# A change to a kernel

A Trainium2 kernel in Tile. Each change is traced through the code before it is run; then its result is given, and at the end why.

## The inputs

From the reference program:

~~~python
D_MODEL = 1024
BATCH = 1
SEQ = 1024
DEPTH = 2
N_Q_A = 8
N_KV_A = 2
HEAD_DIM_A = 64
W_A = N_Q_A * HEAD_DIM_A
W_KV_A = N_KV_A * HEAD_DIM_A
WINDOW = 128
BLOCK = 128
N_HEADS_B = 4
HEAD_DIM_B = 128
W_B = N_HEADS_B * HEAD_DIM_B
N_HEADS_C = 4
DK_C = 128
DV_C = 256
WK_C = N_HEADS_C * DK_C
WV_C = N_HEADS_C * DV_C
GATE_RANK = 16
GATE_TEMP = 16.0
N_MEM = 256
N_HEADS_M = 4
HEAD_DIM_M = 128
W_M = N_HEADS_M * HEAD_DIM_M
CHUNK = 16
EPS = 1e-6
MASK_VALUE = -1e30
MIN_GATE = 1e-30
N_EVEN = (DEPTH + 1) // 2
N_ODD = DEPTH // 2
EVEN_SIZES = (W_A, W_KV_A, W_KV_A, W_A, W_B, W_B, W_B, W_B, W_B, W_M, W_M)
ODD_SIZES = (WK_C, WK_C, WV_C, WV_C, GATE_RANK, GATE_RANK, W_M, W_M)
EVEN_IN = sum(EVEN_SIZES)
ODD_IN = sum(ODD_SIZES)
MIX_EVEN = W_A + W_B + W_M
MIX_ODD = WV_C + W_M
kernel_name = "hybrid_bidir_swa_hgrn2_gla_mem"
_drawn_inputs = setup_inputs
def setup_inputs(seed: int = 0) -> dict:
    key = jax.random.key(seed)
    ks = jax.random.split(key, 18)
    nrm = lambda k, shape, scale: jax.random.normal(k, shape, jnp.float32) * scale
    return {
        "x": nrm(ks[0], (BATCH, SEQ, D_MODEL), 1.0),
        "mem": nrm(ks[1], (BATCH, N_MEM, D_MODEL), 1.0),
        "norm_even": 1.0 + nrm(ks[2], (N_EVEN, D_MODEL), 0.02),
        "w_in_even": nrm(ks[3], (N_EVEN, D_MODEL, EVEN_IN), D_MODEL ** -0.5),
        "sink": nrm(ks[4], (N_EVEN, N_Q_A), 0.5),
        "lb_param": nrm(ks[5], (N_EVEN, 2, W_B), 0.5),
        "hgrn_norm": 1.0 + nrm(ks[6], (N_EVEN, W_B), 0.02),
        "w_out_even": nrm(ks[7], (N_EVEN, MIX_EVEN, D_MODEL), MIX_EVEN ** -0.5),
        "norm_odd": 1.0 + nrm(ks[8], (N_ODD, D_MODEL), 0.02),
        "w_in_odd": nrm(ks[9], (N_ODD, D_MODEL, ODD_IN), D_MODEL ** -0.5),
        "w_gate_up": nrm(ks[10], (N_ODD, 2, GATE_RANK, WK_C), GATE_RANK ** -0.5),
        "b_gate": nrm(ks[11], (N_ODD, 2, WK_C), 0.1),
        "gla_norm": 1.0 + nrm(ks[12], (N_ODD, WV_C), 0.02),
        "w_out_odd": nrm(ks[13], (N_ODD, MIX_ODD, D_MODEL), MIX_ODD ** -0.5),
        "mem_norm": 1.0 + nrm(ks[14], (D_MODEL,), 0.02),
        "w_mem_kv": nrm(ks[15], (DEPTH, D_MODEL, 2 * W_M), D_MODEL ** -0.5),
        "final_norm": 1.0 + nrm(ks[16], (D_MODEL,), 0.02),
    }
def setup_inputs(seed=0):
    import zlib
    import numpy as np
    out = dict(_drawn_inputs(seed))
    spreads = {}
    factors = {'norm_even': 4.539,
     'sink': 8.0,
     'hgrn_norm': 6.768,
     'norm_odd': 3.461,
     'b_gate': 3.184,
     'gla_norm': 6.894,
     'mem_norm': 8.0,
     'final_norm': 2.858}
    for name, (base, spread) in spreads.items():
        noise = np.random.default_rng([zlib.crc32(name.encode()), seed]).standard_normal(out[name].shape)
        drawn = base * np.exp(spread * noise) if base else spread * noise
        out[name] = __import__('jax').numpy.asarray(drawn.astype(out[name].dtype))
    for name, factor in factors.items():
        out[name] = (out[name] * factor).astype(out[name].dtype)
    return out
~~~

## The kernel

This version passes the check below.

~~~python
import math
from contextlib import ExitStack
import concourse.bass as bass
import concourse.tile as tile
from concourse import mybir
from concourse.masks import make_identity
from concourse._compat import with_exitstack
F32 = mybir.dt.float32
F32R = mybir.dt.float32r
I32 = mybir.dt.int32
AF = mybir.ActivationFunctionType
ALU = mybir.AluOpType
AX = mybir.AxisListType
PSUM = bass.MemoryType.PSUM
P = 128
D = 1024
SEQ = 1024
NT = SEQ // P
KT = D // P
EPS = 1e-6
NMEM = 256
WARM = 12
MASK = -1e30
def sub(a, off, dims):
    return bass.AP(tensor=a.tensor, offset=a.offset + off, ap=[a.ap[0]] + [list(d) for d in dims])
def f32(a):
    return a.bitcast(F32)
@with_exitstack
def tile_kernel(ctx, tc, x, mem, norm_even, w_in_even, sink, lb_param, hgrn_norm, w_out_even,
                norm_odd, w_in_odd, w_gate_up, b_gate, gla_norm, w_out_odd,
                mem_norm, w_mem_kv, final_norm, out):
    nc = tc.nc
    x, mem, out = x[0], mem[0], out[0]
    w_in = [w_in_even[0], w_in_odd[0]]
    w_out = [w_out_even[0], w_out_odd[0]]
    cp = ctx.enter_context(tc.tile_pool(name="cp", bufs=1))
    sb = ctx.enter_context(tc.tile_pool(name="sb", bufs=1))
    pp = ctx.enter_context(tc.tile_pool(name="pp", bufs=1, space=PSUM))
    dp = ctx.enter_context(tc.tile_pool(name="dp", bufs=1, space=bass.MemoryType.DRAM))
    BUFS = dict(hT=4, wr=2, wh=3, wl=3, big=2, t8=3, i4=4, s4=4, ms=3, xi=2, t2=3, sf=4, sm=7, sm5=2, tsm=2)
    PTAG = dict(mm="mm", lv="lv", at="at", so="so", u="lv", kt="at")
    PBUFS = dict(mm=2, lv=2, at=2, so=2)
    n_ = [0]
    def st(shape, tag, dt=F32):
        n_[0] += 1
        return sb.tile(shape, dt, tag=tag, name=f"{tag}_{n_[0]}", bufs=BUFS[tag])
    def pt(tag, shape=(P, 512)):
        n_[0] += 1
        tag = PTAG[tag]
        return pp.tile(list(shape), F32, tag=tag, name=f"p{tag}_{n_[0]}", bufs=PBUFS[tag])
    ident = cp.tile([P, P], F32, name="ident", tag="ident")
    make_identity(nc, ident)
    NV = 52
    V_NE, V_NO, V_MN, V_HN, V_GN, V_LB, V_BG = 0, 8, 16, 24, 28, 36, 44
    vec = cp.tile([P, NV], F32, name="vec", tag="vec")
    def vectors():
        vrow = st([NV, P], "t2")
        for off, src, n in ((V_MN, mem_norm, 8), (V_NE, norm_even[0], 8), (V_NO, norm_odd[0], 8),
                            (V_HN, hgrn_norm[0], 4), (V_GN, gla_norm[0], 8)):
            load(vrow[off:off + n, :], src.rearrange("(a p) -> a p", p=P))
        load(vrow[V_LB:V_LB + 8, :], lb_param[0].rearrange("d (a p) -> (d a) p", p=P))
        load(vrow[V_BG:V_BG + 8, :], b_gate[0].rearrange("d (a p) -> (d a) p", p=P))
        for _ in range(WARM):
            nc.tensor.matmul(pt("mm")[:, :P], ident, ident, start=True, stop=True)
        vps = pt("so", (P, NV))
        nc.tensor.transpose(vps, vrow, ident[:NV, :NV])
        nc.vector.tensor_copy(vec, vps)
    lbv = vec[:, V_LB:V_LB + 8]
    lbt = cp.tile([P, 4, 8], F32, name="lbt", tag="lbt")
    lbx, lbe, lblo, lb1 = (lbt[:, i, :] for i in range(4))
    def lower_bound():
        nc.vector.tensor_tensor(lbx, lbv, lbv, ALU.max)
        nc.vector.tensor_tensor(lbx, lbv, lbx, ALU.subtract)
        nc.scalar.activation(lbe, lbx, AF.Exp)
        nc.vector.reciprocal(lbx, lbe)
        nc.vector.tensor_tensor(lbe, lbe, lbx, ALU.mult)
        nc.vector.tensor_tensor(lblo, lbe, lbe, ALU.subtract)
        nc.vector.tensor_scalar(lb1, lblo, -1.0, 1.0, ALU.mult, ALU.add)
    mi = cp.tile([P, 2, 32], I32, name="mi", tag="mi")
    masks = {w: cp.tile([P, 32], I32, name=f"mask{w}", tag=f"mask{w}") for w in (16, 8, 4, 2, 1)}
    def make_masks():
        nc.gpsimd.iota(mi[:, 0, :], pattern=[[0, 32]], base=0, channel_multiplier=1)
        nc.gpsimd.iota(mi[:, 1, :], pattern=[[1, 32]], base=0, channel_multiplier=0)
        nc.vector.tensor_tensor(mi[:, 0, :], mi[:, 0, :], mi[:, 1, :], ALU.bitwise_xor)
        nc.vector.tensor_scalar(mi[:, 0, :], mi[:, 0, :], 31, None, ALU.bitwise_and)
        for w in (16, 8, 4, 2, 1):
            m = masks[w]
            if w < 16:
                nc.vector.tensor_scalar(mi[:, 1, :], mi[:, 0, :], float(w), None, ALU.is_ge)
                nc.vector.tensor_scalar(m, mi[:, 0, :], float(2 * w), None, ALU.is_lt)
                nc.vector.tensor_tensor(m, m, mi[:, 1, :], ALU.mult)
            else:
                nc.vector.tensor_scalar(m, mi[:, 0, :], float(w), None, ALU.is_lt)
    nsl = cp.tile([P, 8], F32, name="nsl", tag="nsl")
    skr = cp.tile([P, 8], F32, name="skr", tag="skr")
    sks = cp.tile([P, 8], F32, name="sks", tag="sks")
    def head_constants():
        nc.gpsimd.dma_start(skr, sink[0:1, :].to_broadcast([P, 8]) if hasattr(sink, "to_broadcast") else sink[0].partition_broadcast(P))
        for h in range(8):
            nc.gpsimd.memset(nsl[:, h:h + 1], -(2.0 ** -(h + 1)))
            nc.vector.tensor_scalar(sks[:, h:h + 1], skr[:, h:h + 1], 2.0 ** (h + 1), None, ALU.mult)
    def rsqrt(ss, n, scale):
        w = st([P, 3, 8], "sm")
        a, y, t = (w[:, i, :n] for i in range(3))
        nc.vector.tensor_scalar(a, ss, scale, EPS, ALU.mult, ALU.add)
        ti = t.bitcast(I32)
        nc.vector.tensor_scalar(ti, a.bitcast(I32), 1, None, ALU.logical_shift_right)
        nc.vector.tensor_scalar(y.bitcast(I32), ti, -1, 0x5F3759DF, ALU.mult, ALU.add)
        if n == 1:
            nc.vector.tensor_scalar(a, a, -0.5, None, ALU.mult)
        for _ in range(3):
            if n == 1:
                nc.vector.scalar_tensor_tensor(t, y, a, y, ALU.mult, ALU.mult)
                nc.vector.scalar_tensor_tensor(y, t, 1.5, y, ALU.add, ALU.mult)
                continue
            nc.vector.tensor_tensor(t, y, y, ALU.mult)
            nc.vector.scalar_tensor_tensor(t, t, -0.5, a, ALU.mult, ALU.mult)
            nc.vector.scalar_tensor_tensor(y, t, 1.5, y, ALU.add, ALU.mult)
        return y
    def load(dst, src):
        return tc.keep_in_program_order(nc.sync.dma_start(dst, src))
    def half(th):
        return slice(th * 512, th * 512 + 512)
    def split_w(raw, hi, lo):
        k = raw.shape[1] // 2
        for i in range(2):
            ks = slice(i * k, i * k + k)
            nc.scalar.copy(hi[:, ks], raw[:, ks])
            nc.vector.tensor_tensor(lo[:, ks], raw[:, ks], f32(hi[:, ks]), ALU.subtract)
    def load_fm(w, cols):
        n = sum(c[1] for c in cols)
        raw = st([P, KT, n], "wr")
        o = 0
        for c0, m in cols:
            load(raw[:, :, o:o + m], w[:, c0:c0 + m].rearrange("(k p) c -> p k c", p=P))
            o += m
        hi, lo = st([P, KT, n], "wh", F32R), st([P, KT, n], "wl", F32R)
        split_w(raw, hi, lo)
        return hi, lo, n
    def load_tm(w, c0, n=256):
        r = []
        for kh in range(2):
            raw = st([P, KT // 2, n], "wr")
            load(raw, w[kh * 512:kh * 512 + 512, c0:c0 + n].rearrange("(k p) c -> p k c", p=P))
            hi, lo = st([P, KT // 2, n], "wh", F32R), st([P, KT // 2, n], "wl", F32R)
            split_w(raw, hi, lo)
            r.append((hi, lo))
        return r
    def mm3(ps, items):
        last = len(items) - 1
        for i, (ah, al, bh, bl) in enumerate(items):
            nc.tensor.matmul(ps, ah, bh, start=(i == 0), stop=False)
            nc.tensor.matmul(ps, ah, bl, start=False, stop=False)
            nc.tensor.matmul(ps, al, bh, start=False, stop=(i == last))
    class Unit:
        def __init__(self, load, run):
            self.load, self.run = load, run
    def then(run):
        return Unit(None, run)
    def proj_fm(w, cols, hT, cb, parts=False):
        box = []
        def run(ths):
            hi, lo, n = box[0]
            for th in ths:
                hh, hl = hT[th]
                ps = pt("mm")[:n, :hh.shape[-1]]
                mm3(ps, [(hi[:, k, :], lo[:, k, :], hh[:, k, :], hl[:, k, :]) for k in range(KT)])
                with tc.high_priority():
                    cb(th, ps)
        def ld():
            box.append(load_fm(w, cols))
        if parts:
            return Unit(ld, lambda: run([0])), then(lambda: run([1]))
        return Unit(ld, lambda: run(range(len(hT))))
    def proj_tm(w, c0, hT, cb, n=256, nt=NT):
        box = []
        def run(t0):
            r = box[0]
            for t in range(t0, min(t0 + 4, nt)):
                ps = pt("mm")[:, :n]
                hh, hl = hT[t // 4]
                ts = slice((t % 4) * P, (t % 4) * P + P)
                mm3(ps, [(hh[:, k, ts], hl[:, k, ts], r[k // 4][0][:, k % 4, :], r[k // 4][1][:, k % 4, :])
                         for k in range(KT)])
                with tc.high_priority():
                    cb(t, ps)
        yield Unit(lambda: box.append(load_tm(w, c0, n)), lambda: run(0))
        if nt > 4:
            yield then(lambda: run(4))
    def norm_T(tiles, gv, hh, hl):
        n = len(tiles)
        ss = st([P, 8], "sm")
        xn = []
        for i, xt in enumerate(tiles):
            if i % 2 == 0:
                x2 = st([P, 2, D], "t8")
            xn.append(x2[:, i % 2, :])
            nc.scalar.activation(xn[i], xt, AF.Square, accum_out=ss[:, i:i + 1])
        with tc.high_priority():
            y = rsqrt(ss[:, :n], n, 1.0 / D)
            for i, xt in enumerate(tiles):
                nc.vector.tensor_scalar(xn[i], xt, y[:, i:i + 1], None, ALU.mult)
        for k in range(KT):
            ps = pt("so")
            for i in range(n):
                nc.tensor.transpose(ps[:, i * P:(i + 1) * P], xn[i][:, k * P:(k + 1) * P], ident)
            pv = ps[:, :n * P]
            g = vec[:, gv + k:gv + k + 1]
            with tc.high_priority():
                nc.scalar.activation(hh[:, k, :], pv, AF.Identity, scale=g)
                nc.vector.scalar_tensor_tensor(hl[:, k, :], pv, g, f32(hh[:, k, :]), ALU.mult, ALU.subtract)
    def new_hT(l):
        return [tuple(st([P, KT, 512], "hT", F32R) for i in range(2)) for th in range(2)]
    N = SEQ
    def scan(X, f, q, cq, kf, kb, ksum, V, dv, done):
        KF, QB, QF, KB = range(4)
        kf(X[:, KF, :])
        kb(X[:, KB, :])
        for s, d in ((QF, 0), (QB, 1)):
            if cq == 1.0:
                nc.vector.tensor_tensor(X[:, s, :], q, f[:, d, :], ALU.mult)
            else:
                nc.vector.scalar_tensor_tensor(X[:, s, :], q, cq, f[:, d, :], ALU.mult, ALU.mult)
        Xa = X[:, 0, :]
        acc = {}
        lv = pt("lv", (P, 256))
        ks = ksum()
        for c in range(NT):
            for r in range(4):
                o = c * P + r * 32
                nc.tensor.matmul(lv[r * 32:r * 32 + 32, c * 32:c * 32 + 32], ks[:, o:o + 32], q[:, o:o + 32],
                                 start=True, stop=True)
        acc = st([P, 256], "sf")
        nc.scalar.copy(acc, lv)
        yield
        T, m = f[:, 0, :], 1
        tt = 1024
        ats = None
        AT = None
        while m < 128:
            nb = N // (2 * m)
            if m <= 16:
                kh = st([P, N], "s4")
                nc.scalar.copy(kh.rearrange("p (b h j) -> p b h j", h=2, j=m),
                               sub(Xa, 0, [[2 * m, nb], [3 * N + m, 2], [1, m]]))
                if m < 16:
                    lv = pt("lv", (P, 256))
                else:
                    ats = [pt("at") for _ in range(2)]
                for c in range(NT):
                    for r in range(4):
                        o = c * P + r * 32
                        if m < 16:
                            dst = lv[r * 32:r * 32 + 32, c * 32:c * 32 + 32]
                        else:
                            a0 = (c % 4) * P + r * 32
                            dst = ats[c // 4][r * 32:r * 32 + 32, a0:a0 + 32]
                        nc.tensor.matmul(dst, kh[:, o:o + 32],
                                         sub(Xa, QB * N + o, [[2 * m, 16 // m], [N + m, 2], [1, m]]),
                                         start=True, stop=True)
                if m < 16:
                    nc.vector.copy_predicated(acc.rearrange("p (c j) -> p c j", j=32),
                                              masks[m][:].unsqueeze(1).to_broadcast([P, NT, 32]),
                                              lv.rearrange("p (c j) -> p c j", j=32))
            else:
                for c in range(NT):
                    for r in range(4):
                        o = c * P + r * 32
                        left = r % 2 == 0 if m == 32 else r < 2
                        if m == 32:
                            t0 = (r + 1) * 32 if left else (r - 1) * 32
                        else:
                            t0 = 64 if left else 0
                        a0 = (c % 4) * P + t0
                        ksl, qsl = (KF, QF) if left else (KB, QB)
                        nc.tensor.matmul(ats[c // 4][r * 32:r * 32 + 32, a0:a0 + m], X[:, ksl, o:o + 32],
                                         X[:, qsl, c * P + t0:c * P + t0 + m], start=True, stop=True)
            for s0, xo, to in ((0, 0, 1), (2, m, 0)):
                for d in range(2):
                    xv = sub(Xa, (s0 + d) * N + xo, [[2 * m, nb], [1, m]])
                    tv = sub(T, to + d * tt, [[2, nb], [0, m]])
                    nc.vector.tensor_tensor(xv, xv, tv, ALU.mult)
            T2 = st([P, 2, nb], "s4" if nb > 256 else ("t2" if nb > 128 else ("sf" if nb > 64 else "tsm")))
            nc.vector.tensor_tensor(T2, sub(T, 0, [[tt, 2], [2, nb]]), sub(T, 1, [[tt, 2], [2, nb]]), ALU.mult)
            T, tt = T2[:, 0, :], nb
            m *= 2
            yield
        AT = st([P, NT, P], "s4")
        for i in range(2):
            nc.scalar.copy(AT[:, 4 * i:4 * i + 4, :].rearrange("p c t -> p (c t)"), ats[i])
        for r in range(4):
            rs = slice(r * 32, r * 32 + 32)
            nc.vector.copy_predicated(AT[rs, :, rs], masks[16][rs, :].unsqueeze(1).to_broadcast([32, NT, 32]),
                                      acc[rs, :].rearrange("p (c j) -> p c j", j=32))
        yield
        def keysT(sl, g):
            ps = pt("kt")
            for i in range(4):
                c = 4 * g + i
                nc.tensor.transpose(ps[:, i * P:(i + 1) * P], X[:, sl, c * P:(c + 1) * P], ident)
            kT = st([P, 4, P], "t2")
            nc.scalar.copy(kT.rearrange("p c t -> p (c t)"), ps)
            return kT
        nsb = 1024 // dv
        SB = [st([P, nsb, dv], "s4") for _ in range(NT // nsb)]
        def Sb(c):
            return SB[c // nsb][:, c % nsb, :]
        kT = None
        for c in range(NT - 1, 0, -1):
            if c % 4 == 3:
                kT = keysT(KB, c // 4)
            u = pt("u")
            nc.tensor.matmul(u[:, :dv], kT[:, c % 4, :], V(c), start=True, stop=True)
            if c == NT - 1:
                nc.vector.tensor_copy(Sb(c - 1), u[:, :dv])
            else:
                nc.vector.scalar_tensor_tensor(Sb(c - 1), Sb(c), T2[:, 1, c:c + 1], u[:, :dv],
                                               ALU.mult, ALU.add)
        yield
        Sf = None
        no = 512 // dv
        kT = None
        late = []
        for c in range(NT):
            g, i = c // 4, c % 4
            if i == 0:
                kT = keysT(KF, g)
            if c % no == 0:
                ob = st([P, no, dv], "t2")
                ss = st([P, 8], "sm")
            cs = slice(c * P, (c + 1) * P)
            po = pt("so")
            ops = [(AT[:, c, :], V(c))]
            if c > 0:
                ops.append((X[:, QF, cs], Sf))
            if c < NT - 1:
                ops.append((X[:, QB, cs], Sb(c)))
            for j, (a, b) in enumerate(ops):
                nc.tensor.matmul(po[:, :dv], a, b, start=(j == 0), stop=(j == len(ops) - 1))
            if c < NT - 1:
                u = pt("u")
                nc.tensor.matmul(u[:, :dv], kT[:, i, :], V(c), start=True, stop=True)
                S2 = st([P, dv], "sf")
                if c == 0:
                    nc.vector.tensor_copy(S2, u[:, :dv])
                else:
                    nc.vector.scalar_tensor_tensor(S2, Sf, T2[:, 0, c:c + 1], u[:, :dv], ALU.mult, ALU.add)
                Sf = S2
            oi = c % no
            nc.scalar.activation(ob[:, oi, :], po[:, :dv], AF.Square, accum_out=ss[:, oi:oi + 1])
            nc.scalar.copy(ob[:, oi, :], po[:, :dv])
            if late and c % no == 0:
                late.pop()()
            if oi == no - 1:
                y = rsqrt(ss[:, :no], no, 1.0 / dv)
                for n in range(no):
                    nc.vector.tensor_scalar(ob[:, n, :], ob[:, n, :], y[:, n:n + 1], None, ALU.mult)
                def out_T(ob=ob, c=c):
                    for j in range(dv // P):
                        ps = pt("kt", (P, no * P))
                        for n in range(no):
                            nc.tensor.transpose(ps[:, n * P:(n + 1) * P], ob[:, n, j * P:(j + 1) * P], ident)
                        done(j, slice((c + 1 - no) * P, (c + 1) * P), ps)
                late.append(out_T)
            if c % 2 == 1:
                yield
        late.pop()()
    def mem_norm_T():
        tiles = []
        for i in range(2):
            mt = st([P, D], "i4")
            load(mt, mem[i * P:(i + 1) * P, :])
            tiles.append(mt)
        vectors()
        mT = st([P, 2, KT, NMEM], "big", F32R)
        norm_T(tiles, V_MN, mT[:, 0], mT[:, 1])
        return mT[:, 0], mT[:, 1]
    def mem_kv(l, mT):
        kh, kl = ([st([P, N], "s4", F32R) for _ in range(2)] for _ in range(2))
        def put(i, c, ps):
            nc.scalar.copy(kh[i][:, c], ps)
            nc.vector.tensor_tensor(kl[i][:, c], ps, f32(kh[i][:, c]), ALU.subtract)
        for h in range(4):
            yield proj_fm(w_mem_kv[l], [(h * P, P)], [mT],
                          lambda th, ps, h=h: put(0, slice(h * NMEM, (h + 1) * NMEM), ps))
        for j in range(2):
            yield from proj_tm(w_mem_kv[l], 512 + 256 * j, [mT], lambda t, ps, j=j: put(
                1, slice(t * 512 + 256 * j, t * 512 + 256 * j + 256), ps), nt=2)
        def store():
            for i in range(2):
                nc.gpsimd.dma_start(kv_dram[l][0][:, i, :], f32(kh[i][:]))
                nc.gpsimd.dma_start(kv_dram[l][1][:, i, :], f32(kl[i][:]))
        yield then(store)
    def mem_attn(h, q, kT, vv, dst):
        for th in range(2):
            pst = [pt("at") for _ in range(2)]
            for hf in range(2):
                s2 = pt("lv", (P, 2, NMEM))
                for i in range(2):
                    t = 4 * th + 2 * hf + i
                    ts = slice(t * P, (t + 1) * P)
                    mm3(s2[:, i, :], [(q[0][:, ts], q[1][:, ts], kT[0][:, h, :], kT[1][:, h, :])])
                nm = st([P, 3, 2], "sm")
                nc.vector.tensor_reduce(nm[:, 0, :], s2, AX.X, ALU.max, negate=True)
                pr = st([P, 2, NMEM], "t2")
                for i in range(2):
                    nc.scalar.activation(pr[:, i, :], s2[:, i, :], AF.Exp, bias=nm[:, 0, i:i + 1],
                                         accum_out=nm[:, 1, i:i + 1])
                nc.vector.reciprocal(nm[:, 2, :], nm[:, 1, :])
                for i in range(2):
                    nc.vector.tensor_scalar(pr[:, i, :], pr[:, i, :], nm[:, 2, i:i + 1], None, ALU.mult)
                for i in range(2):
                    for b in range(2):
                        c0 = (2 * hf + i) * P
                        nc.tensor.transpose(pst[b][:, c0:c0 + P], pr[:, i, b * P:(b + 1) * P], ident)
            po = pt("so")
            hs = slice(h * P, (h + 1) * P)
            for b in range(2):
                ph, pl = st([P, 512], "s4", F32R), st([P, 512], "s4", F32R)
                nc.scalar.copy(ph, pst[b])
                nc.vector.tensor_tensor(pl, pst[b], f32(ph), ALU.subtract)
                vh, vl = vv[0][:, b, hs], vv[1][:, b, hs]
                nc.tensor.matmul(po, vh, ph, start=(b == 0), stop=False)
                nc.tensor.matmul(po, vl, ph, start=False, stop=False)
                nc.tensor.matmul(po, vh, pl, start=False, stop=(b == 1))
            nc.scalar.copy(dst[:, half(th)], po)
            yield
    def win_bias():
        db = st([P, 384], "t2")
        di = st([P, 384], "t2", I32)
        dm = st([P, 384], "t2")
        nc.gpsimd.iota(di, pattern=[[-1, 384]], base=128, channel_multiplier=1)
        nc.vector.tensor_copy(db, di)
        nc.vector.tensor_scalar(dm, db, -1.0, None, ALU.mult)
        nc.vector.tensor_tensor(db, db, dm, ALU.min)
        nc.vector.tensor_scalar(dm, db, -128.0, MASK, ALU.is_lt, ALU.mult)
        nc.vector.tensor_tensor(db, db, dm, ALU.add)
        return db
    def win_attn(kv, qs_, kh, kl, va, dst):
        db = win_bias()
        ks = slice(64 * kv, 64 * kv + 64)
        hs = slice(4 * kv, 4 * kv + 4)
        for qt in range(NT):
            b0, b1 = max(qt - 1, 0), min(qt + 1, NT - 1)
            nb = b1 - b0 + 1
            nk = nb * P
            d0 = (b0 - qt + 1) * P
            qs = slice(qt * P, (qt + 1) * P)
            kk = slice(b0 * P, b0 * P + nk)
            sm = st([P, 5, 4], "sm5")
            mx, sums, bia, es, ri = (sm[:, i, :] for i in range(5))
            pr = [st([P, 2, 384], "s4") for _ in range(2)]
            pr = [pr[g // 2][:, g % 2, :] for g in range(4)]
            for g in range(4):
                h = 4 * kv + g
                s = pt("lv")[:, :nk]
                nc.tensor.matmul(s, qs_[g][:, qs], kh[:, kk], start=True, stop=False)
                nc.tensor.matmul(s, qs_[g][ks, qs], kl[ks, kk], start=False, stop=True)
                nc.vector.tensor_tensor_reduce(out=pr[g][:, :nk], in0=s, in1=db[:, d0:d0 + nk], scale=1.0,
                                               scalar=sks[:, h:h + 1], op0=ALU.add, op1=ALU.max,
                                               accum_out=mx[:, g:g + 1])
            nc.vector.tensor_tensor(bia, mx, nsl[:, hs], ALU.mult)
            nc.vector.tensor_tensor(es, bia, skr[:, hs], ALU.add)
            nc.scalar.activation(es, es, AF.Exp)
            for g in range(4):
                nc.scalar.activation(pr[g][:, :nk], pr[g][:, :nk], AF.Exp, bias=bia[:, g:g + 1],
                                     scale=2.0 ** -(4 * kv + g + 1), accum_out=sums[:, g:g + 1])
            nc.vector.tensor_tensor(ri, sums, es, ALU.add)
            nc.vector.reciprocal(ri, ri)
            for g in range(4):
                nc.vector.tensor_scalar(pr[g][:, :nk], pr[g][:, :nk], ri[:, g:g + 1], None, ALU.mult)
            po = pt("so", (P, 256))
            for b in range(nb):
                ps = pt("at")
                for g in range(4):
                    nc.tensor.transpose(ps[:, g * P:(g + 1) * P], pr[g][:, b * P:(b + 1) * P], ident)
                PT = st([P, 512], "t2")
                (nc.scalar.copy if b != 1 else nc.vector.tensor_copy)(PT, ps)
                for i in range(2):
                    nc.tensor.matmul(po[64 * i:64 * i + 64, :], va[:, b0 + b, ks], PT[:, 256 * i:256 * i + 256],
                                     start=(b == 0), stop=(b == nb - 1))
            nc.scalar.copy(dst[:, :, qs], po.rearrange("p (g t) -> p g t", g=2))
            yield
    def split_mix(mixes, t):
        ml = []
        for mx in mixes:
            for kh in range(2):
                src = mx[:, 2 * kh:2 * kh + 2, t * P:(t + 1) * P]
                ms = st([P, 2, 2, P], "ms", F32R)
                with tc.high_priority():
                    nc.scalar.copy(ms[:, 0], src)
                    nc.vector.tensor_tensor(ms[:, 1], src, f32(ms[:, 0]), ALU.subtract)
                ml.append(ms)
        return ml
    def group_out(load_rows, mix, yout):
        ws = []
        def load_w(nh):
            r = []
            for kh in range(2):
                raw = st([P, 2, 512], "wr")
                load_rows(raw, kh, nh)
                hi, lo = st([P, 2, 512], "wh", F32R), st([P, 2, 512], "wl", F32R)
                split_w(raw, hi, lo)
                r.append((hi, lo))
            ws.append(r)
        def run(nh, t0):
            r = ws[nh]
            for t in range(t0, t0 + 2):
                ml = split_mix([mix], t)
                ps = pt("mm")
                mm3(ps, [(ml[k // 2][:, 0, k % 2, :], ml[k // 2][:, 1, k % 2, :], r[k // 2][0][:, k % 2, :],
                          r[k // 2][1][:, k % 2, :]) for k in range(4)])
                yt = st([P, 512], "xi")
                with tc.high_priority():
                    nc.scalar.copy(yt, ps)
                nc.gpsimd.dma_start(yout(t)[:, nh * 512:nh * 512 + 512], yt)
        loads = {(0, 0): 0, (0, 4): 1}
        for nh in range(2):
            for t0 in range(0, NT, 2):
                w = loads.get((nh, t0))
                yield Unit(None if w is None else lambda w=w: load_w(w), lambda nh=nh, t0=t0: run(nh, t0))
    def last_out(load_rows, mixes, xin, yin, finish):
        tiles = []
        for nh in range(2):
            hi, lo = st([P, KT, 512], "hT", F32R), st([P, KT, 512], "hT", F32R)
            for kh in range(4):
                raw = st([P, 2, 512], "wr")
                load_rows[kh // 2](raw, kh % 2, nh)
                split_w(raw, hi[:, 2 * kh:2 * kh + 2, :], lo[:, 2 * kh:2 * kh + 2, :])
            for t in range(NT):
                if nh == 0:
                    xt = st([P, D], "i4" if t < 4 else "s4")
                    yt = st([P, D], "t8")
                    load(xt, xin(t))
                    load(yt, yin(t))
                    nc.vector.tensor_tensor(xt, xt, yt, ALU.add)
                    tiles.append(xt)
                ml = split_mix(mixes, t)
                ps = pt("mm")
                mm3(ps, [(ml[k // 2][:, 0, k % 2, :], ml[k // 2][:, 1, k % 2, :], hi[:, k, :], lo[:, k, :])
                         for k in range(KT)])
                xs = tiles[t][:, nh * 512:nh * 512 + 512]
                with tc.high_priority():
                    nc.vector.tensor_tensor(xs, ps, xs, ALU.add)
                finish(t, nh, tiles)
    def x_dram(name):
        xs = [dp.tile([P, D], F32, name=f"{name}_{t}", tag=f"{name}_{t}") for t in range(NT)]
        return lambda t: xs[t]
    side = []
    done_ = [0]
    cur = [None]
    def side_step():
        while True:
            if cur[0] is None:
                if not side:
                    return False
                cur[0] = side.pop(0)
            try:
                next(cur[0])
                return True
            except StopIteration:
                cur[0] = None
                done_[0] += 1
    def until(n):
        while done_[0] < n and side_step():
            pass
    def chain(*gs):
        for g in gs:
            yield from g
    def weave(main, k):
        ready = []
        def flush():
            while ready:
                u = ready.pop(0)
                u.run()
                for _ in range(k):
                    side_step()
        for u in main:
            if isinstance(u, int):
                flush()
                until(u)
                continue
            if u.load is not None:
                u.load()
            flush()
            ready.append(u)
        flush()
    def rows_plain(l, r0):
        def fn(raw, kh, nh):
            a = r0 + kh * 256
            load(raw, w_out[l][a:a + 256, nh * 512:nh * 512 + 512].rearrange("(k p) c -> p k c", p=P))
        return fn
    def rows_win(raw, kh, nh):
        for i in range(2):
            a = 256 * kh + 128 * i
            load(raw[64 * i:64 * i + 64, :, :],
                 w_out[0][a:a + 128, nh * 512:nh * 512 + 512].rearrange("(k p) c -> p k c", p=64))
    def x_tile(t):
        return x[t * P:(t + 1) * P, :]
    def x_load():
        xb = st([P, 4, D], "big")
        tiles = []
        for t in range(NT):
            tiles.append(xb[:, t, :] if t < 4 else st([P, D], "i4"))
            load(tiles[t], x_tile(t))
            if t % 4 == 3:
                yield tiles[t - 3:]
    def gate(l, cols, hT, mix, j):
        def cb(th, ps):
            tmp = st([P, 512], "t2")
            nc.scalar.activation(tmp, ps, AF.Silu)
            ds = mix[0][:, j, half(th)]
            nc.vector.tensor_tensor(ds, ds, tmp, ALU.mult)
        return proj_fm(w_in[l], cols, hT, cb)
    def m_queries(l, hT, c_q, mix):
        kv = [st([P, 2, N], "t8", F32R) for _ in range(2)]
        for i in range(2):
            load(f32(kv[i]), kv_dram[l][i])
        kT = [t[:, 0, :].rearrange("p (h s) -> p h s", h=4) for t in kv]
        vv = [t[:, 1, :].rearrange("p (t c) -> p t c", t=2) for t in kv]
        def attn(h, q):
            if mix[0] is None:
                mix[0] = mix_tile()
            yield from mem_attn(h, q, kT, vv, mix[0][:, h, :])
        for h in range(4):
            q = [st([P, N], "i4", F32R) for _ in range(2)]
            def cb(th, ps, q=q):
                hs = half(th)
                nc.scalar.mul(q[0][:, hs], ps, 128.0 ** -0.5)
                nc.vector.scalar_tensor_tensor(q[1][:, hs], ps, 128.0 ** -0.5, f32(q[0][:, hs]), ALU.mult, ALU.subtract)
            yield proj_fm(w_in[l], [(c_q + h * P, P)], hT, cb)
            yield then(lambda h=h, q=q: side.append(attn(h, q)))
    def mix_tile():
        return st([P, 4, N], "big")
    O_QA, O_KA, O_GA, O_QB, O_ZF, O_ZB, O_IB, O_GB, O_QM, O_GM = (
        0, 512, 768, 1280, 1792, 2304, 2816, 3328, 3840, 4352)
    W0 = w_in[0]
    hT = new_hT(0)
    kv_dram = [[dp.tile([P, 2, N], F32, name=f"kv{l}_{i}", tag=f"kv{l}_{i}") for i in range(2)] for l in range(2)]
    mT = mem_norm_T()
    xl = x_load()
    xh = []
    def constants():
        lower_bound()
        make_masks()
        head_constants()
    def start():
        k0, k1 = mem_kv(0, mT), mem_kv(1, mT)
        yield from (next(k0) for _ in range(2))
        yield then(lambda: xh.append(next(xl)))
        yield from (next(k0) for _ in range(2))
        yield then(lambda: norm_T(xh[0], V_NE, *hT[0]))
        yield then(lambda: xh.append(next(xl)))
        yield from k0
        yield then(constants)
        yield from (next(k1) for _ in range(2))
        yield then(lambda: norm_T(xh[1], V_NE, *hT[1]))
        yield from k1
    mixA, mixB, mixM = [None], [None], [None]
    XB = [None]
    def b_head(h, V):
        q, f = st([P, N], "i4"), st([P, 2, N], "t8")
        kr = [st([P, N], "i4") for _ in range(2)]
        def cq(th, ps):
            qs = q[:, half(th)]
            nc.scalar.activation(qs, ps, AF.Sigmoid)
            nc.vector.tensor_tensor(qs, ps, qs, ALU.mult)
        yield proj_fm(W0, [(O_QB + h * P, P)], hT, cq)
        for d, o in ((0, O_ZF), (1, O_ZB)):
            def cb(th, ps, d=d):
                lo, l1 = lblo[:, 4 * d + h:4 * d + h + 1], lb1[:, 4 * d + h:4 * d + h + 1]
                fs = f[:, d, half(th)]
                nc.scalar.activation(fs, ps, AF.Sigmoid)
                nc.scalar.activation(kr[d][:, half(th)], ps, AF.Sigmoid, scale=-1.0)
                nc.vector.tensor_scalar(fs, fs, l1, lo, ALU.mult, ALU.add)
                nc.vector.tensor_scalar(fs, fs, 1e-30, None, ALU.max)
            yield proj_fm(W0, [(o + h * P, P)], hT, cb)
        def fill(d):
            l1 = lb1[:, 4 * d + h:4 * d + h + 1]
            return lambda dst: nc.vector.tensor_scalar(dst, kr[d], l1, None, ALU.mult)
        def ksum():
            k = st([P, N], "s4")
            nc.vector.tensor_tensor(k, XB[0][:, 0, :], XB[0][:, 3, :], ALU.add)
            return k
        def done(j_, cs, ps):
            if mixB[0] is None:
                mixB[0] = mix_tile()
            nc.scalar.activation(mixB[0][:, h, cs], ps, AF.Identity, scale=vec[:, V_HN + h:V_HN + h + 1])
        def go():
            if XB[0] is None:
                XB[0] = st([P, 4, N], "big")
            side.append(scan(XB[0], f, q, 1.0, fill(0), fill(1), ksum, V, P, done))
        yield then(go)
    def even_main():
        for pair in range(2):
            Vt = st([P, NT, 256], "t8")
            yield from proj_tm(W0, O_IB + 256 * pair, hT, lambda t, ps, Vt=Vt: nc.vector.tensor_copy(Vt[:, t, :], ps))
            for j in range(2):
                yield from b_head(2 * pair + j, lambda c, j=j, Vt=Vt: Vt[:, c, 128 * j:128 * j + 128])
        yield 2
        for h in range(2):
            yield gate(0, [(O_GB + h * P, P)], hT, mixB, h)
        kvA = st([P, NT, 2 * P], "t8")
        yield from proj_tm(W0, O_KA, hT, lambda t, ps: nc.scalar.copy(kvA[:, t, :], ps))
        keys = []
        def split_keys():
            kh, kl = st([P, 2, N], "t8", F32R), st([P, N], "t8", F32R)
            keys.extend([kh, kl])
            for th in range(2):
                pk = pt("so")
                for i in range(4):
                    nc.tensor.transpose(pk[:, i * P:(i + 1) * P], kvA[:, 4 * th + i, 0:P], ident)
                ts = half(th)
                for kv in range(2):
                    r, o = slice(64 * kv, 64 * kv + 64), slice(64 - 64 * kv, 128 - 64 * kv)
                    nc.scalar.copy(kh[r, kv, ts], pk[r, :])
                    nc.scalar.copy(kh[o, kv, ts], pk[r, :])
                    nc.vector.tensor_tensor(kl[r, ts], pk[r, :], f32(kh[r, kv, ts]), ALU.subtract)
        def q_group(kv):
            qs_ = []
            for p in range(2):
                qp = [st([P, N], "i4", F32R) for _ in range(2)]
                qs_ += qp
                def cb(th, ps, p=p, qp=qp):
                    ts = half(th)
                    r, o = slice(64 * kv, 64 * kv + 64), slice(64 - 64 * kv, 128 - 64 * kv)
                    for j in range(2):
                        sc = 0.125 * 2.0 ** (4 * kv + 2 * p + j + 1)
                        a = slice(64 * j, 64 * j + 64)
                        nc.scalar.mul(qp[j][r, ts], ps[a, :], sc)
                        if j == kv:
                            h_ = f32(qp[j][r, ts])
                        else:
                            tmp = st([P, 512], "t2", F32R)
                            nc.scalar.mul(tmp[a, :], ps[a, :], sc)
                            h_ = f32(tmp[a, :])
                        nc.vector.scalar_tensor_tensor(qp[j][o, ts], ps[a, :], sc, h_, ALU.mult, ALU.subtract)
                yield proj_fm(W0, [(O_QA + 256 * kv + 128 * p, P)], hT, cb)
            def go():
                if mixA[0] is None:
                    mixA[0] = mix_tile()
                side.append(win_attn(kv, qs_, keys[0][:, kv, :], keys[1], kvA[:, :, P:2 * P], mixA[0][:, 2 * kv:2 * kv + 2, :]))
            return then(go)
        def gate_A(kv):
            for i in range(2):
                c = O_GA + 256 * kv + 64 * i
                yield gate(0, [(c, 64), (c + 128, 64)], hT, mixA, 2 * kv + i)
        x1 = x_dram("x1")
        win0 = yield from q_group(0)
        yield 3
        yield gate(0, [(O_GB + 2 * P, P)], hT, mixB, 2)
        yield 4
        yield then(split_keys)
        yield win0
        yield gate(0, [(O_GB + 3 * P, P)], hT, mixB, 3)
        outB = group_out(rows_plain(0, 512), mixB[0], x1)
        yield from (next(outB) for _ in range(4))
        yield 5
        win1 = yield from q_group(1)
        yield win1
        yield from outB
        yield from gate_A(0)
        yield 6
        mq = m_queries(0, hT, O_QM, mixM)
        yield from (next(mq) for _ in range(4))
        yield from gate_A(1)
        yield from mq
        for h in range(4):
            yield 7 + h
            yield gate(0, [(O_GM + h * P, P)], hT, mixM, h)
        def finish(t, nh, tiles):
            if nh == 1:
                nc.gpsimd.dma_start(x2(t), tiles[t])
            if nh == 1 and t % 4 == 3:
                th = t // 4
                hT1.append((st([P, KT, 512], "hT", F32R), st([P, KT, 512], "hT", F32R)))
                norm_T(tiles[4 * th:4 * th + 4], V_NO, *hT1[th])
        yield then(lambda: last_out([rows_win, rows_plain(0, 1024)], [mixA[0], mixM[0]], x_tile, x1, finish))
    hT1 = []
    x2 = x_dram("x2")
    weave(chain(start(), even_main()), 3)
    O_QC, O_KC, O_VC, O_GC, O_R, O_QM1, O_GM1 = 0, 512, 1024, 2048, 3072, 3104, 3616
    W1 = w_in[1]
    wgr, wg = st([32, 2, 512], "wr"), st([P, 2, 512], "i4", F32R)
    nc.gpsimd.memset(wgr, 0.0)
    for d in range(2):
        nc.gpsimd.dma_start(wgr[16 * d:16 * d + 16, d, :], w_gate_up[0, d])
    nc.scalar.copy(wg[0:32], wgr)
    nc.scalar.copy(wg[32:64], wgr)
    nc.scalar.copy(wg[96:128], wgr)
    nc.vector.tensor_tensor(wg[64:96], wgr, f32(wg[0:32]), ALU.subtract)
    rT = st([P, N], "i4", F32R)
    def r_proj():
        raw, wr = st([P, KT, 32], "t2"), st([P, KT, 64], "t2", F32R)
        def ld():
            load(raw, W1[:, O_R:O_R + 32].rearrange("(k p) c -> p k c", p=P))
            nc.scalar.copy(wr[:, :, 0:32], raw)
            nc.vector.tensor_tensor(wr[:, :, 32:64], raw, f32(wr[:, :, 0:32]), ALU.subtract)
        def run(th):
            hh, hl = hT1[th]
            ps = pt("mm")
            for k in range(KT):
                nc.tensor.matmul(ps[0:64, :], wr[:, k, :], hh[:, k, :], start=(k == 0), stop=False)
                nc.tensor.matmul(ps[0:64, :], wr[:, k, :], hl[:, k, :], start=False, stop=(k == KT - 1))
            hs = half(th)
            nc.scalar.copy(rT[0:32, hs], ps[0:32, :])
            nc.vector.tensor_tensor(rT[32:64, hs], ps[0:32, :], f32(rT[0:32, hs]), ALU.subtract)
            nc.scalar.copy(rT[64:96, hs], ps[0:32, :])
            nc.scalar.copy(rT[96:128, hs], ps[32:64, :])
        return Unit(ld, lambda: run(0)), then(lambda: run(1))
    XC = [None]
    mixC = [[None], [None]]
    mixM1 = [None]
    def c_head(h):
        q, k, f = st([P, N], "i4"), st([P, N], "i4"), st([P, 2, N], "t8")
        def decay(d):
            pin = h in (0, 3) and d == 0
            if pin:
                tc.keep_in_program_order(nc.scalar.preload_act_table_set("natural_log_exp_and_others"))
            b = vec[:, V_BG + 4 * d + h:V_BG + 4 * d + h + 1]
            mn = []
            for th in range(2):
                ps = pt("so")
                nc.tensor.matmul(ps, wg[:, d, h * P:(h + 1) * P], rT[:, half(th)], start=True, stop=True)
                mn.append(st([P, 512], "t2"))
                nc.vector.tensor_scalar(mn[th], ps, b, 0.0, ALU.add, ALU.min)
                nc.scalar.activation(f[:, d, half(th)], ps, AF.Abs, bias=b)
            fd = f[:, d, :]
            e = nc.scalar.activation(fd, fd, AF.Exp, scale=-1.0)
            if pin:
                tc.keep_in_program_order(e)
            nc.scalar.activation(fd, fd, AF.Ln, bias=1.0)
            for th in range(2):
                fs = f[:, d, half(th)]
                nc.vector.tensor_tensor(fs, mn[th], fs, ALU.subtract)
            nc.scalar.activation(fd, fd, AF.Exp, scale=1.0 / 16.0)
        qu = proj_fm(W1, [(O_QC + h * P, P)], hT1,
                     lambda th, ps: nc.scalar.mul(q[:, half(th)], ps, 2.0 * 128.0 ** -0.5), h == 0)
        ku = proj_fm(W1, [(O_KC + h * P, P)], hT1, lambda th, ps: nc.scalar.copy(k[:, half(th)], ps), h == 0)
        if h == 0:
            ru = r_proj()
            yield from (ru[0], qu[0], ku[0], ru[1], then(lambda: decay(0)), qu[1], then(lambda: decay(1)), ku[1])
        else:
            yield from (then(lambda: decay(0)), qu, then(lambda: decay(1)), ku)
        Vt = st([P, NT, 256], "t8")
        yield from proj_tm(W1, O_VC + 256 * h, hT1, lambda t, ps: nc.vector.tensor_copy(Vt[:, t, :], ps))
        def done(j, cs, ps):
            mix = mixC[h // 2]
            if mix[0] is None:
                mix[0] = mix_tile()
            gn = vec[:, V_GN + 2 * h + j:V_GN + 2 * h + j + 1]
            nc.scalar.activation(mix[0][:, 2 * (h % 2) + j, cs], ps, AF.Identity, scale=gn)
        def go():
            if XC[0] is None:
                XC[0] = st([P, 4, N], "big")
            side.append(scan(XC[0], f, q, 0.5, lambda dst: nc.scalar.copy(dst, k), lambda dst: nc.scalar.copy(dst, k),
                             lambda: k, lambda c: Vt[:, c, :], 256, done))
        yield then(go)
    n0 = done_[0] + (cur[0] is not None) + len(side)
    def c_gates(h):
        for j in range(2):
            yield gate(1, [(O_GC + h * 256 + j * P, P)], hT1, mixC[h // 2], 2 * (h % 2) + j)
    def odd_main():
        for h in range(3):
            yield from c_head(h)
        for h in range(2):
            yield n0 + h + 1
            yield from c_gates(h)
        x3 = x_dram("x3")
        yield from group_out(rows_plain(1, 0), mixC[0][0], x3)
        yield from c_head(3)
        yield n0 + 3
        yield from c_gates(2)
        yield from m_queries(1, hT1, O_QM1, mixM1)
        yield n0 + 4
        yield from c_gates(3)
        for h in range(4):
            yield n0 + 5 + h
            yield gate(1, [(O_GM1 + h * P, P)], hT1, mixM1, h)
        fn = st([P, D], "t8")
        nc.gpsimd.dma_start(fn, final_norm.partition_broadcast(P))
        sq = [st([P, 2, 8], "sm5") for _ in range(2)]
        def finish(t, nh, tiles):
            xt, hs = tiles[t], half(nh)
            junk = st([P, 512], "t2")
            with tc.high_priority():
                nc.scalar.activation(junk, xt[:, hs], AF.Square, accum_out=sq[nh][:, 0, t:t + 1])
            if nh == 0:
                return
            def rest():
                i0 = nc.vector.tensor_tensor(sq[1][:, 1, t:t + 1], sq[0][:, 0, t:t + 1], sq[1][:, 0, t:t + 1], ALU.add)
                if t == NT - 2:
                    tc.keep_in_program_order(i0)
                y = rsqrt(sq[1][:, 1, t:t + 1], 1, 1.0 / D)
                for i in range(2):
                    xs = xt[:, half(i)]
                    if t < NT - 1:
                        nc.vector.scalar_tensor_tensor(xs, xs, y[:, 0:1], fn[:, half(i)], ALU.mult, ALU.mult)
                    else:
                        nc.vector.tensor_tensor(xs, xs, fn[:, half(i)], ALU.mult)
                        if i == 0:
                            nc.vector.tensor_scalar(xs, xs, y[:, 0:1], None, ALU.mult)
                        else:
                            nc.scalar.mul(xs, xs, y[:, 0:1])
                    (nc.sync if i == 0 else nc.scalar).dma_start(out[t * P:(t + 1) * P, half(i)], xs)
            tail.append(rest)
            if t != NT - 2:
                while tail:
                    tail.pop(0)()
        tail = []
        yield then(lambda: last_out([rows_plain(1, 512), rows_plain(1, 1024)], [mixC[1][0], mixM1[0]], x2, x3, finish))
    weave(odd_main(), 3)
_INS = ['x', 'mem', 'norm_even', 'w_in_even', 'sink', 'lb_param', 'hgrn_norm', 'w_out_even', 'norm_odd', 'w_in_odd',
        'w_gate_up', 'b_gate', 'gla_norm', 'w_out_odd', 'mem_norm', 'w_mem_kv', 'final_norm']
_OUTS = [((1, 1024, 1024), 'float32')]
def kernel(**inputs):
    import numpy as _np
    import concourse.bacc as _bacc
    import concourse.tile as _tile
    from concourse import mybir as _mybir
    from concourse.bass_utils import run_bass_kernel_spmd as _run
    nc = _bacc.Bacc("TRN2", target_bir_lowering=False, num_devices=1)
    arrays, args = {}, []
    for name in _INS:
        a = _np.ascontiguousarray(inputs[name])
        arrays[f"in_{name}_dram"] = a
        args.append(nc.dram_tensor(f"in_{name}_dram", a.shape, _mybir.dt.from_np(a.dtype), kind="ExternalInput").ap())
    for i, (shape, dtype) in enumerate(_OUTS):
        dt = _mybir.dt.from_np(_np.dtype(dtype))
        args.append(nc.dram_tensor(f"out_{i}_dram", shape, dt, kind="ExternalOutput").ap())
    with _tile.TileContext(nc) as tc:
        tile_kernel(tc, *args)
    r = _run(nc, [arrays], core_ids=[0])
    return r.results[0]["out_0_dram"]
~~~

## The check

Each version is built for the chip and then run in the instruction-level simulator with its race detector on. The run must end, and the outputs must be finite and agree with the reference within bounds. A version can fail by a data race, a semaphore race, a deadlock, NaN or inf, wrong values, a read of memory that it has not written, or a refusal by the build. The simulator fills memory that was never written with NaN and refuses most reads of bytes that still belong to an earlier tile. Tile gives a tile its slot at its first write; tiles of one tag take their slots in the order in which the code first writes them, while other ready work may be reordered; a deadlock over slots is found when the kernel is built.

## Change 1, to the kernel above

~~~diff
--- before.py
+++ after.py
@@ -20,6 +20,7 @@
 EPS = 1e-6
 NMEM = 256
 WARM = 12
+LD = 1
 MASK = -1e30
 def sub(a, off, dims):
     return bass.AP(tensor=a.tensor, offset=a.offset + off, ap=[a.ap[0]] + [list(d) for d in dims])
@@ -37,9 +38,9 @@
     sb = ctx.enter_context(tc.tile_pool(name="sb", bufs=1))
     pp = ctx.enter_context(tc.tile_pool(name="pp", bufs=1, space=PSUM))
     dp = ctx.enter_context(tc.tile_pool(name="dp", bufs=1, space=bass.MemoryType.DRAM))
-    BUFS = dict(hT=4, wr=2, wh=3, wl=3, big=2, t8=3, i4=4, s4=4, ms=3, xi=2, t2=3, sf=4, sm=7, sm5=2, tsm=2)
+    BUFS = dict(hT=4, wr=2, wh=3, wl=3, big=2, t8=3, i4=4, s4=4, ms=3, xi=2, t2=4, sf=2, sm=7, sm5=2, tsm=2)
     PTAG = dict(mm="mm", lv="lv", at="at", so="so", u="lv", kt="at")
-    PBUFS = dict(mm=2, lv=2, at=2, so=2)
+    PBUFS = dict(mm=3, lv=2, at=1, so=2)
     n_ = [0]
     def st(shape, tag, dt=F32):
         n_[0] += 1
@@ -306,19 +307,23 @@
         def Sb(c):
             return SB[c // nsb][:, c % nsb, :]
         kT = None
+        UN = 2
         for c in range(NT - 1, 0, -1):
             if c % 4 == 3:
                 kT = keysT(KB, c // 4)
-            u = pt("u")
-            nc.tensor.matmul(u[:, :dv], kT[:, c % 4, :], V(c), start=True, stop=True)
+            ui = (NT - 1 - c) % UN
+            if ui == 0:
+                ut = pt("u")
+            u = ut[:, ui * dv:ui * dv + dv]
+            nc.tensor.matmul(u, kT[:, c % 4, :], V(c), start=True, stop=True)
             if c == NT - 1:
-                nc.vector.tensor_copy(Sb(c - 1), u[:, :dv])
+                nc.vector.tensor_copy(Sb(c - 1), u)
             else:
-                nc.vector.scalar_tensor_tensor(Sb(c - 1), Sb(c), T2[:, 1, c:c + 1], u[:, :dv],
-                                               ALU.mult, ALU.add)
+                nc.vector.scalar_tensor_tensor(Sb(c - 1), Sb(c), T2[:, 1, c:c + 1], u, ALU.mult, ALU.add)
         yield
         Sf = None
         no = 512 // dv
+        UF = UN
         kT = None
         late = []
         for c in range(NT):
@@ -338,19 +343,22 @@
             for j, (a, b) in enumerate(ops):
                 nc.tensor.matmul(po[:, :dv], a, b, start=(j == 0), stop=(j == len(ops) - 1))
             if c < NT - 1:
-                u = pt("u")
-                nc.tensor.matmul(u[:, :dv], kT[:, i, :], V(c), start=True, stop=True)
+                ui = c % UF
+                if ui == 0:
+                    ut = pt("u")
+                u = ut[:, ui * dv:ui * dv + dv]
+                nc.tensor.matmul(u, kT[:, i, :], V(c), start=True, stop=True)
                 S2 = st([P, dv], "sf")
                 if c == 0:
-                    nc.vector.tensor_copy(S2, u[:, :dv])
+                    nc.vector.tensor_copy(S2, u)
                 else:
-                    nc.vector.scalar_tensor_tensor(S2, Sf, T2[:, 0, c:c + 1], u[:, :dv], ALU.mult, ALU.add)
+                    nc.vector.scalar_tensor_tensor(S2, Sf, T2[:, 0, c:c + 1], u, ALU.mult, ALU.add)
                 Sf = S2
             oi = c % no
             nc.scalar.activation(ob[:, oi, :], po[:, :dv], AF.Square, accum_out=ss[:, oi:oi + 1])
             nc.scalar.copy(ob[:, oi, :], po[:, :dv])
-            if late and c % no == 0:
-                late.pop()()
+            if len(late) > LD and c % no == 0:
+                late.pop(0)()
             if oi == no - 1:
                 y = rsqrt(ss[:, :no], no, 1.0 / dv)
                 for n in range(no):
@@ -364,7 +372,8 @@
                 late.append(out_T)
             if c % 2 == 1:
                 yield
-        late.pop()()
+        while late:
+            late.pop(0)()
     def mem_norm_T():
         tiles = []
         for i in range(2):
~~~

### Trace

1. The hunks in order.
 - `LD = 1`: a module constant, read only in the scan's forward loop.
 - `BUFS`: `t2` goes from 3 to 4 slots and `sf` from 4 to 2.
 - `PBUFS`: `mm` goes from 2 to 3 and `at` from 2 to 1. `kt` maps to tag `at`, and `u` maps to `lv`.
 - Backward loop: two `u` updates share one `lv` tile, at columns `ui*dv:ui*dv+dv`, with `UN = 2`.
 - `UF = UN`, used by the forward loop in the same way.
 - Forward `u`/`S2`: the same sharing, with `S2` from `sf`.
 - `late`: popped from the front once more than `LD` entries wait.
 - Tail: `while late` drains what is left.

2. PSUM space. Each `pt` tile is padded to a bank. The sum is mm 3 + lv 2 + at 1 + so 2 = 8 banks, against the eight banks per partition that the Trainium skill's PSUM page gives. It fits exactly, so there is no refusal for PSUM space. In SBUF, `t2` tiles are at most 2 KiB (512 fp32) and so is the extra slot. `sf` tiles are at most 1 KiB (256 fp32), so two fewer return about 2 KiB. Growth is about zero.

3. Shared `u` tile. With dv = 128 the halves are columns 0:128 and 128:256. With dv = 256 they are 0:256 and 256:512, which ends exactly at the bank. Backward c runs 7..1, so `ui` is 0,1,0,1,0,1,0 and every `ui == 0` makes a new tile before use. Forward c runs 0..6 with `ui` 0,1,0,1,0,1,0, the same. Does the second `start=True` harm the first half? The PSUM page says that flag clears written-bits over the bank and not the data. The first half is a finished one-matmul group that is never added to again, so its value stands. A VectorE read of half 0 against a TensorE write of half 1 is in one tile and one bank, where Tile serializes the two engines. No cycle arises, since the read of half 0 needs only its own matmul and the previous state. This closes.

4. `sf` with two slots. Users in one scan are `acc` (first), `T2` at m = 4 (nb = 1024/8 = 128, so `nb > 64` picks `sf`), then `S2`. At m = 2 nb is 256 and the tag is `t2`; at m = 8 nb is 64 and the tag is `tsm`. So `acc` and the m = 4 `T2` fill both slots. That `T2` is last read at m = 8, and `acc` is last read in the `copy_predicated` into `AT`, before the first `S2`. Forward, `S2` for c needs only `Sf` from c−1 live; the matmul on `X[:, QF, cs]` reads `Sf` before the next-but-one `S2`. Two are enough, and this closes.

5. `late` at dv = 256, no = 2. Closures are appended at c = 1, 3, 5, 7. At c = 2 the length is 1, so none runs; at c = 4 it is 2, so the first runs; at c = 6 the second runs. The tail drains two. `out_T` binds `ob` and `c` as defaults, so each closure keeps its own. The `t2` order is kT0, ob0, ob1, kT1, ob2, ob3. ob2 takes kT0's slot, free after c = 3, and ob3 takes ob0's, free after the pop at c = 4. Four slots are just enough within the scan. At dv = 128, no = 4, closures come at c = 3 and 7 and only the tail drains them. With c = 5 just yielded at dv = 256, kT1, ob1 and ob2 would leave one slot for a woven `decay`, if one ran there, and `decay` has two `mn` tiles. That is possible trouble, not settled.

6. `at` with one slot. Which code holds two `at` tiles together? In the scan: `ats = [pt("at") for _ in range(2)]`, made at m = 16. At m = 16 the loop writes `ats[c // 4]`: c = 0..3 write `ats[0]`, and c = 4 makes the first write of `ats[1]`. At m = 32 and m = 64 both are written again for all eight c. Both are read only after the `while`, by `nc.scalar.copy(AT[:, 4 * i:4 * i + 4, :]..., ats[i])`.

7. Can `ats[1]` obtain a slot? A tile's slot is freed after all its accessors. `ats[0]` has its last accessor in the copy for i = 0. So the c = 4 matmul at m = 16 must wait for that copy.

8. Could a reordering let `ats[0]` finish first? The copy needs the m = 32 and m = 64 matmuls into `ats[0]`. These read `X[:, ksl, o:o + 32]` and `X[:, qsl, ...]` as updated at the end of the m = 16 trip by `nc.vector.tensor_tensor(xv, xv, tv, ALU.mult)`. With m = 16, nb = 32, each `xv` spans positions of all 1024 columns in steps of 32, so one instruction covers c = 0..7. The m = 16 matmuls for c = 4..7 read the moving operand `sub(Xa, QB * N + o, ...)`, the QB and QF rows of that same `X`. The update of QB and QF must therefore come after them.

9. The chain closes on itself: first write of `ats[1]` (c = 4, m = 16) waits for the release of `ats[0]`; the release waits for the `AT` copy; the copy waits for the m = 32 matmuls into `ats[0]`; these wait for the m = 16 update of `X`; the update waits for the m = 16 matmul at c = 4. Each edge is a data or slot dependence, so no schedule escapes it. The passing code had two `at` slots, one per `ats` tile, so the cycle was absent there.

10. Other `at` users. `mem_attn` makes `pst = [pt("at") for _ in range(2)]` too. `pst[1]` is first written in the hf = 0 trip, while `pst[0]` still awaits the hf = 1 transposes and its copies into `ph` and `pl`; this is a second likely stall, though hf = 1 might be moved ahead. `win_attn`, `keysT` and `out_T` hold one `at` tile at a time and close.

11. Weighing. The bank sharing, the `sf` cut and the queue of closures hold up within the scan. The single `at` slot against two simultaneously live `ats` tiles is certain on every schedule and is met in the first `b_head` scan. A slot deadlock is found while the kernel is built, so no value is ever computed. The forecast is a deadlock at build.

Verdict before the run: it deadlocks (chance of passing: 2 in 100).

### Result

The version deadlocked.

~~~text
DeadlockException: Deadlock detected!
Tile tsm_205_1838 (needed by I-1839, InstTensorTensor from kernel.py::285) is waiting for a slot of tag 'tsm' of pool 'sb' (bufs=2); all of that tag's slots are held by tsm_195_1692, tsm_199_1734.
Tile pat_198_1697 (needed by I-1714, InstMatmult from kernel.py::259) is waiting for a slot of tag 'at' of pool 'pp' (bufs=1); all of that tag's slots are held by pat_197_1696.
Tile t8_275_2401 (needed by I-2811, InstActivation from kernel.py::682) is waiting for a slot of tag 't8' of pool 'sb' (bufs=3); all of that tag's slots are held by t8_134_983, t8_169_1411, t8_234_2039.
Tile wh_379_3364 (needed by I-3366, InstTensorCopy from kernel.py::129) is waiting for a slot of tag 'wh' of pool 'sb' (bufs=3); all of that tag's slots are held by wh_310_2780, wh_352_3043, wh_364_3176.
Tile wr_434_3786 (needed by I-3787, InstDMACopy from kernel.py::122) is waiting for a slot of tag 'wr' of pool 'sb' (bufs=2); all of that tag's slots are held by wr_378_3362, wr_431_3778.
Tile pmm_339_2964 (needed by I-2965, InstMatmult from kernel.py::153) is waiting for a slot of tag 'mm' of pool 'pp' (bufs=3); all of that tag's slots are held by pmm_312_2786, pmm_313_2815, pmm_338_2935.
If the tiles on a line above must be live at the same time, raise bufs= for their tag or give some of them another tag.
  line 940, in kernel: with _tile.TileContext(nc) as tc:
~~~

## Trying a fix

Steps 6 to 9 found this fault. `pat_197_1696` is `ats[0]`, holding the one `at` slot; `pat_198_1697` is `ats[1]`, first written by I-1714 at line 259. The line's `at=1` set it off. A second slot also serves `pst`; with `mm=3` kept, one `lv` slot must pay.

~~~diff
--- before.py
+++ after.py
@@ -41,5 +41,5 @@
     BUFS = dict(hT=4, wr=2, wh=3, wl=3, big=2, t8=3, i4=4, s4=4, ms=3, xi=2, t2=4, sf=2, sm=7, sm5=2, tsm=2)
     PTAG = dict(mm="mm", lv="lv", at="at", so="so", u="lv", kt="at")
-    PBUFS = dict(mm=3, lv=2, at=1, so=2)
+    PBUFS = dict(mm=3, lv=1, at=2, so=2)
     n_ = [0]
     def st(shape, tag, dt=F32):
~~~

Both `ats` tiles, and both `pst` tiles, now have slots. The total is 3 + 1 + 2 + 2 = 8 banks. The new risk is `lv=1`, but every `lv` tile is read out before the next is written: score tiles within their trip, `u` pairs before the `yield`. The forward queue peaks at four `t2` tiles, and the weave runs `decay` before the forward loop starts. A hidden slot cycle elsewhere is possible but unlikely. Chance of passing: 88 in 100.

The patched version passed the check.

The run confirms that a second `at` slot, paid for by `lv=1`, cures the fault within eight banks and keeps `mm=3`. It gives up the overlap of two `lv` tiles, so scores and `u` pairs take turns on one bank. "one `lv` slot must pay" is too strong: a bank had to come from some tag, and `lv` was a choice. No hunk was tested alone, and the patched version was not run on a chip.

## Why change 1 failed

The rule comes from the code and the build's message: tiles of one tag that must be live together need separate slots, whenever the later one's first write has to come before the work that releases the earlier one. Before the change, `at=2` gave each `ats` tile its own slot, so that first write waited for nothing that depended on it.

On a chip. The build stops while the instructions are being ordered, so no program exists and nothing reaches a chip.

The trace in hindsight. Steps 6 to 9 hold and decided it. Step 10's `mem_attn` stall is a guess: the hf = 1 transposes into `pst[0]` need nothing from `pst[1]`. The patched version has `at=2`, so that doubt has no bearing there. Step 5's `t2` doubt is not settled by the first stop, but the patched version keeps `t2=4` and `sf=2` and ends without a deadlock. The bank sharing of step 3 was not reached by the failing build; the patched version keeps it and passes.

To carry over. When a tag's `bufs` is cut, find the code that holds several tiles of that tag at once, and check whether the first write of a later one must precede the work that releases an earlier one.
